# A change to a kernel

A Trainium2 kernel in raw Bass. Each change is traced through the code before it is run; then its result is given, and at the end why.

## The inputs

From the reference program:

~~~python
D_MODEL = 1024
BATCH = 1
SEQ = 512
DEPTH = 2
GRID_W = 64
HEAD_DIM = 64
QBLK = 128
EPS = 1e-6
NEG_INF = -1e30
ROPE_THETA = 10000.0
A_HEADS = 4
A_WIN_R = 8
A_WIN_C = 16
A_COL_BLK = 16
A_KEY_COLS = 32
B_HEADS = 4
B_KV_HEADS = 2
B_WINDOW = 128
T5_BUCKETS = 32
T5_MAX_DIST = 128
C_HEADS = 4
C_KV_HEADS = 2
D_HEADS = 4
D_Q_LORA = 256
D_KV_LORA = 128
D_NOPE = 64
D_ROPE = 32
D_V = 64
N_BRANCH = 4
BRANCH_W = 256
D_FF = ((8 * D_MODEL + 3 * 256 - 1) // (3 * 256)) * 256
A_W = A_HEADS * HEAD_DIM
B_QW = B_HEADS * HEAD_DIM
B_KVW = B_KV_HEADS * HEAD_DIM
C_QW = C_HEADS * HEAD_DIM
C_KVW = C_KV_HEADS * HEAD_DIM
IN_SPLITS = (A_W, A_W, A_W, B_QW, B_KVW, B_KVW, C_QW, C_KVW, C_KVW,
             D_Q_LORA, D_KV_LORA, D_ROPE, N_BRANCH * D_MODEL)
IN_WIDTH = sum(IN_SPLITS)
kernel_name = 'hybrid_gated_encoder_block'
_drawn_inputs = setup_inputs
def setup_inputs(seed: int = 0) -> dict:
    key = jax.random.key(seed)
    ks = jax.random.split(key, 20)
    f32 = jnp.float32
    def nrm(k, shape, scale):
        return jax.random.normal(k, shape, f32) * scale
    def gain(k, shape):
        return 1.0 + 0.05 * jax.random.normal(k, shape, f32)
    return {
        'x': nrm(ks[0], (BATCH, SEQ, D_MODEL), 1.0),
        'w_in': nrm(ks[1], (DEPTH, D_MODEL, IN_WIDTH), D_MODEL ** -0.5),
        'a_rpb': nrm(ks[2], (DEPTH, A_HEADS, 2 * A_WIN_R - 1, 2 * A_WIN_C - 1), 0.5),
        'b_sink': nrm(ks[3], (DEPTH, B_HEADS), 1.0),
        't5_bias': nrm(ks[4], (T5_BUCKETS, B_HEADS), 0.5),
        'c_q_norm': gain(ks[5], (DEPTH, HEAD_DIM)),
        'c_k_norm': gain(ks[6], (DEPTH, HEAD_DIM)),
        'd_q_norm': gain(ks[7], (DEPTH, D_Q_LORA)),
        'd_kv_norm': gain(ks[8], (DEPTH, D_KV_LORA)),
        'd_w_q_up': nrm(ks[9], (DEPTH, D_Q_LORA, D_HEADS * (D_NOPE + D_ROPE)), D_Q_LORA ** -0.5),
        'd_w_kv_up': nrm(ks[10], (DEPTH, D_KV_LORA, D_HEADS * (D_NOPE + D_V)), D_KV_LORA ** -0.5),
        'w_branch': nrm(ks[11], (DEPTH, N_BRANCH, BRANCH_W, D_MODEL), BRANCH_W ** -0.5),
        'w_out': nrm(ks[12], (DEPTH, D_MODEL, D_MODEL), D_MODEL ** -0.5),
        'ln_pre_mix': gain(ks[13], (DEPTH, D_MODEL)),
        'ln_post_mix': gain(ks[14], (DEPTH, D_MODEL)),
        'ln_pre_ffn': gain(ks[15], (DEPTH, D_MODEL)),
        'ln_post_ffn': gain(ks[16], (DEPTH, D_MODEL)),
        'ffn_w_gu': nrm(ks[17], (DEPTH, D_MODEL, 2 * D_FF), D_MODEL ** -0.5),
        'ffn_w_down': nrm(ks[18], (DEPTH, D_FF, D_MODEL), D_FF ** -0.5),
    }
def setup_inputs(seed=0):
    import zlib
    import numpy as np
    out = dict(_drawn_inputs(seed))
    spreads = {}
    factors = {'b_sink': 8.0, 'c_q_norm': 3.47, 'c_k_norm': 3.959, 'd_q_norm': 2.903}
    for name, (base, spread) in spreads.items():
        noise = np.random.default_rng([zlib.crc32(name.encode()), seed]).standard_normal(out[name].shape)
        drawn = base * np.exp(spread * noise) if base else spread * noise
        out[name] = __import__('jax').numpy.asarray(drawn.astype(out[name].dtype))
    for name, factor in factors.items():
        out[name] = (out[name] * factor).astype(out[name].dtype)
    return out
~~~

## The kernel

This version passes the check below. Parts that the changes do not touch are left out, as marked.

~~~python
from contextlib import ExitStack
import numpy as np
import concourse.bass as bass
from concourse import mybir
ALU = mybir.AluOpType
ACT = mybir.ActivationFunctionType
AX = mybir.AxisListType
F32 = mybir.dt.float32
F32R = mybir.dt.float32r
I32 = mybir.dt.int32
P = 128
DM = 1024
KD = DM // P
S = 512
NT = S // P
L = 2
HD = 64
GRID_W, ROWS = 64, 8
# ... lines 19 to 22 left out
QL, KVL, ROPE, DQK = 256, 128, 32, 96
ROPE_THETA = 10000.0
BR = "DABC"
W_IN_AT = dict(Aq=0, Ak=256, Av=512, Bq=768, Bkv=1024, Cq=1280, Ckv=1536, Dlat=1792, gates=2208)
N_LAT = W_IN_AT["gates"] - W_IN_AT["Dlat"]
# ... lines 28 to 43 left out
Y0 = {b: 16 * i + 8 for i, b in enumerate(BR)}
# ... lines 45 to 47 left out
N_MAIN = DOWNM0 + KD
WORK = []
for _b in BR:
    WORK += dict(D=["Dlat0", "Dlat1", "Dlat2"] + [f"Dq{t}" for t in range(NT)] + [f"Dkv{t}" for t in range(NT)],
                 A=["Aq0", "Aq1", "Ak0", "Ak1", "Av0", "Av1"], B=["Bq0", "Bq1", "Bk", "Bv"],
                 C=["Cq0", "Cq1", "Ck", "Cv"])[_b]
    WORK += [("score", _b, h, t) for h in range(4) for t in range(NT)]
WORK_AT = {n: i for i, n in enumerate(WORK)}
N_WORK = len(WORK)
TURN = [("stat", "pre_mix"), ("spread", "pre_mix")]
for _b in BR:
    TURN += dict(D=[("latent", c) for c in range(3)] + [(x, h) for h in range(4) for x in ("Dq", "Dk")],
                 B=["Bv0", "Bv1"], C=[("C", c) for c in range(3)]).get(_b, [])
    TURN += [("prob", _b, h, k) for h in range(4) for k in range(NT)]
for _n in ("post_mix", "pre_ffn", "post_ffn"):
# ... lines 63 to 70 stand in the diff
    SPLIT += dict(D=[("latent", c) for c in range(3)] + [("V", "D", t) for t in range(NT)]
                  + [(x, h) for h in range(4) for x in ("Dq", "Dk")],
                  A=["Aq0", "Aq1", "Ak0", "Ak1"] + [("V", "A", t) for t in range(NT)],
                  B=["Bq0", "Bq1", "Bk"] + [("V", "B", t) for t in range(NT)],
                  C=[("V", "C", t) for t in range(NT)] + [("C", c) for c in range(3)])[_b]
# ... lines 76 to 83 left out
COPY = [f"Dlat{t}" for t in range(NT)] + [f"Dq{t}" for t in range(NT)] + [f"Dk{t}" for t in range(NT)] + ["Cq0", "Cq1", "Ck"]
COPY_AT = {n: i for i, n in enumerate(COPY)}
# ... lines 86 to 102 stand in the diff
def banded(b):
    return b in "AB"
# ... lines 105 to 119 left out
BIAS_X = 512
# ... lines 121 to 124 left out
def at(l, per_layer, n):
    return l * per_layer + n
def view(ap, dims):
    return bass.AP(tensor=ap.tensor, offset=ap.offset, ap=[list(ap.ap[0])] + [list(d) for d in dims])
def program(nc, stream, x_in, const_in, params_in, rpb_in, t5_in, hot_in, out):
# ... lines 130 to 133 left out
    base = (nc.sbuf_base + 31) // 32 * 32
# ... lines 135 to 138 left out
    K = 1024
    x = sb("x", [P, KD, S], F32, 0)
    h_hi = sb("h_hi", [P, KD, S], F32R, 16 * K)
    h_lo = sb("h_lo", [P, KD, S], F32R, 32 * K)
# ... lines 143 to 145 left out
    Z = 96 * K
    gates = sb("gates", [P, KD, S], F32, Z)
    merged = sb("merged", [P, KD, S], F32, Z + 16 * K)
# ... lines 149 to 153 left out
    yt = sb("yt", [P, 2, S], F32, Z + 52 * K)
    QT, KT = Z + 56 * K, Z + 72 * K
# ... lines 156 to 161 left out
    d_tm = sb("d_tm", [P, NT, 416], F32, QT)
    d_sq = sb("d_sq", [P, NT, 384], F32, QT + 6656)
# ... lines 164 to 175 left out
    t5_row = sb("t5_row", [4, BIAS_X], F32, QT + 4 * K)
    V = Z + 88 * K
# ... lines 178 to 187 left out
    r_all = sb("r_all", [P, S], F32, at_params + (4 * N_PARAM + 31) // 32 * 32 + 320)
    def scratch(name, offset):
# ... lines 190 to 196 stand in the diff
        return const[:, CONST[name][0]:CONST[name][1]]
    def param(name, j=0, n=1):
# ... lines 199 to 202 left out
    r_in, r_out, r_tmp = tiny[:, 0:24], tiny[:, 24:48], tiny[:, 48:72]
    r_token = tiny[:, 72:76]
# ... lines 205 to 208 left out
    with ExitStack() as ctx:
        def psum(name):
            return ctx.enter_context(nc.psum_tensor(name, [P, 512], F32))
        def sem(name):
            return ctx.enter_context(nc.semaphore(name))
        main = [psum(f"main{i}") for i in range(2)]
        work = [psum(f"work{i}") for i in range(3)]
        turn = [psum(f"turn{i}") for i in range(2)]
        pv = psum("pv")
# ... lines 218 to 224 left out
        main_done = sem("main_done")
# ... lines 226 to 228 left out
        pv_done = sem("pv_done")
        hi_done = sem("hi_done")
        lo_done = sem("lo_done")
        copied = sem("copied")
# ... lines 233 to 236 left out
        tanh_done = sem("tanh_done")
        y_used = sem("y_used")
        merged_done = sem("merged_done")
        squared = sem("squared")
        kept_done = sem("kept_done")
# ... lines 242 to 248 stand in the diff
        gate_scaled = sem("gate_scaled")
        summed = sem("summed")
        factor_done = sem("factor_done")
        scaled = sem("scaled")
        x_dve = sem("x_dve")
        x_pool = sem("x_pool")
# ... lines 255 to 264 left out
        t5_mm = sem("t5_mm")
        t5_copied = sem("t5_copied")
        t5_ready = sem("t5_ready")
        rpb_sem = sem("rpb_sem")
        rpb_in_place = sem("rpb_in_place")
# ... lines 270 to 276 left out
        def _(sp):
            sp.dma_start(hot[:, :], hot_in).then_inc(t5_loaded, 16)
            sp.dma_start(t5[:, :], t5_in).then_inc(t5_loaded, 16)
            def load(l, n, slot, size):
                sp.wait_ge(piece_split, l * NP_ + n + 1)
                src = stream[bass.ds(l * NP_ + n, 1), :, 0:size].rearrange("a p c -> (a p) c")
                sp.dma_start(raw[:, slot, 0:size], src).then_inc(piece_in[slot], 16)
            sp.dma_start(const[:, :], const_in).then_inc(loaded, 16)
            with sp.Fori(0, L) as l:
# ... lines 286 to 289 left out
                        load(l, 2 * i + s, s, 2048)
                with sp.Fori(DOWN0 // 2, NP_ // 2) as i:
# ... lines 292 to 303 stand in the diff
                pool.sem_inc(waited, 1)
                pool.tensor_scalar(w_hi[:, slot, 0:size], raw[:, slot, 0:size], 1.0, 0.0, ALU.mult, ALU.add).then_inc(piece_hi, 1)
# ... lines 306 to 312 left out
            def free_after(l, n):
# ... lines 314 to 320 left out
                if name.startswith("out"):
                    return main_done, at(l, N_MAIN, WOUT0 + 2 * int(name[3:]) + 2 + 1)
                if name.startswith("gate"):
                    return main_done, at(l, N_MAIN, GATE0[name[4]] + 2 * int(name[5]) + 2 + 1)
# ... lines 325 to 339 stand in the diff
                    for s in range(2):
                        split(l, (2 * i + s, i), s, 2048, (main_done, at(l, N_MAIN, (2 * i + s - OUT0) * 2 + WOUT0 - 2 + 1)))
                for n in (DOWN0, DOWN0 + 1):
                    split(l, n, n % 2, KH * P, (main_done, at(l, N_MAIN, (n - OUT0) * 2 + WOUT0 - 2 + 1)))
# ... lines 344 to 349 stand in the diff
            pe.wait_ge(t5_loaded, 32)
            pe.matmul(work[0][0:4, :], t5[:, :], hot[:, :], start=True, stop=True).then_inc(t5_mm, 1)
            pe.wait_ge(t5_copied, 1)
# ... lines 353 to 359 left out
            def wait_split(l, name):
                pe.wait_ge(lo_done, at(l, N_SPLIT, SPLIT_AT[name] + 1))
# ... lines 362 to 390 left out
            def wait_turn(l, t):
# ... lines 392 to 403 left out
                elif n in ("Bv0", "Bv1"):
                    wait_split(l, ("V", "B", 2 * int(n[2]) + 1))
                else:
                    wait_split(l, n)
            def mean_square(l, name):
                sc, t = scratch_of[name], TURN_AT[("stat", name)]
                wait_turn(l, t)
                def tile(sq, first, last):
                    for tt in range(NT):
                        mm = pe.matmul(turn[t % 2][:, tt:tt + 1], sq[:, P * tt:P * tt + P], mean,
# ... lines 414 to 426 stand in the diff
            def spread(l, name):
                t = TURN_AT[("spread", name)]
                wait_turn(l, t)
                pe.wait_ge(factor_done, at(l, 4, NORMS.index(name) + 1))
# ... lines 431 to 433 left out
            def gate_steps(l, b, point):
                before = GATE_POINTS[b][point - 1] if point else 0
                for s in range(before, GATE_POINTS[b][point]):
                    j, k, which = s // STEPS, s % STEPS // 3, s % 3
                    m = GATE0[b] + j
                    if s % STEPS == 0:
                        wait_main(l, m)
                        if j % 2 == 0:
                            wait_piece(l, PIECE[f"gate{b}{j // 2}"])
                    slot = PIECE[f"gate{b}{j // 2}"] % 2
                    col = 256 * k + P * (j % 2)
                    w = (w_lo if which == 2 else w_hi)[:, slot, col:col + P]
                    mm = pe.matmul(main[m % 2][:, :], w, (h_lo if which == 1 else h_hi)[:, k, :],
                                   start=(s % STEPS == 0), stop=(s % STEPS == STEPS - 1))
                    if s % STEPS == STEPS - 1:
                        mm.then_inc(main_done, 1)
# ... lines 450 to 483 left out
            def head(l, b, h):
                (q_h, q_l), (k_h, k_l) = queries(b, h), keys(b, h)
                for t in range(NT):
                    w = WORK_AT[("score", b, h, t)]
                    ks = window(b, t)
# ... lines 489 to 493 left out
                def turn_prob(k):
# ... lines 495 to 497 left out
                    pe.wait_ge(prob_done, at(l, 64, 16 * BR.index(b) + 4 * h + qs[-1] + 1))
                    for q in qs:
                        a = P * (k - window(b, q)[0])
# ... lines 501 to 506 stand in the diff
                    v = slice(HD * (h % 2), HD * (h % 2) + P)
# ... lines 508 to 510 left out
                    if h % 2 == 1 and k == NT - 1:
                        mm.then_inc(pv_done, 1)
# ... lines 513 to 522 left out
                turn_prob(3)
# ... lines 524 to 529 stand in the diff
                for d in range(KD):
                    m = Y0[b] + d
# ... lines 532 to 538 left out
                    mm.then_inc(main_done, 1)
            with pe.Fori(0, L) as l:
# ... lines 541 to 556 left out
                gate_steps(l, "D", 0)
                spread(l, "pre_mix")
                gate_steps(l, "D", 1)
# ... lines 560 to 562 left out
                gate_steps(l, "D", 2)
# ... lines 564 to 580 left out
                gate_steps(l, "D", 3)
# ... lines 582 to 586 left out
                        gate_steps(l, "D", 4 + 2 * h + i)
# ... lines 588 to 596 left out
                for j in range(2):
# ... lines 598 to 604 stand in the diff
                for j in range(2):
# ... lines 606 to 609 left out
                pe.wait_ge(feature_done, at(l, len(FEATURE), FEATURE.index("Bv") + 1))
                for j in range(2):
# ... lines 612 to 618 stand in the diff
                by_token(l, "Cq0", PIECE["Cq"], (0, 1), 0, 256, 256)
# ... lines 620 to 623 left out
                gate_steps(l, "C", 0)
# ... lines 625 to 630 stand in the diff
                    head(l, "C", h)
                branch_out(l, "C")
                with pe.Fori(0, 2) as i:
                    for s in range(2):
                        pe.wait_ge(piece_split, l * NP_ + 2 * i + (OUT0 + s + 3))
                        for j in range(2):
                            m = 2 * s + j
                            if m < 2:
                                pe.wait_ge(y_used, at(l, 4 * KD, 3 * KD + 6 + m + 1))
                            pe.wait_ge(kept_done, l * 2 * KD + 4 * i + m + 1)
                            for k in range(KD):
                                if m == 0:
                                    wait_split(l, ("merged", k))
                                a = 256 * k + P * j
                                mm = three(main[m % 2][:, :], w_hi[:, s, a:a + P], w_lo[:, s, a:a + P],
                                           h_hi[:, k, :], h_lo[:, k, :], k == 0, k == KD - 1)
# ... lines 647 to 656 stand in the diff
                            a = 256 * k + P * j
                            mm = three(ffn_bank[s][j][:, :], w_hi[:, s, a:a + P], w_lo[:, s, a:a + P],
                                       h_hi[:, k, :], h_lo[:, k, :], k == 0, k == KD - 1)
# ... lines 660 to 671 stand in the diff
                        gate_up(i, s, (0,))
                        gate_up(i, s, (1,))
# ... lines 674 to 689 left out
        def _(act):
# ... lines 691 to 696 left out
            def wait_work_done(l, name):
                act.wait_ge(work_done, at(l, N_WORK, WORK_AT[name] + 1))
            copies = iter(COPY)
            def copy(l, name, dst, src):
                assert next(copies) == name
                act.activation(dst, src, ACT.Copy).then_inc(copied, 1)
            def keep(l, name):
                i, sc, kept = NORMS.index(name), scratch_of[name], kept_of[name]
                m0 = WOUT0 if name == "post_mix" else DOWNM0
# ... lines 706 to 727 stand in the diff
                for j in gate_tiles(b, point):
                    act.wait_ge(gate_scaled, at(l, 4 * KD, KD * BR.index(b) + j + 1))
                    act.activation(gates[:, j, :], gates[:, j, :], ACT.Tanh, scale=0.5).then_inc(tanh_done, 1)
            def value_parts(l, b, t, src, scale=1.0):
                hi(l, ("V", b, t), value_place(v_hi, b, t), src, scale)
            def head(l, b, h):
# ... lines 734 to 750 left out
                if h % 2:
                    act.wait_ge(pv_done, at(l, 9, 1 + 2 * BR.index(b) + h // 2 + 1))
                    dst, src = o_hi[:, h // 2, :], pv[:, :]
# ... lines 754 to 759 stand in the diff
            act.wait_ge(t5_copied, 1)
            act.dma_start(t5_first, t5_row[:, :]).then_inc(t5_sem, 16)
            act.wait_ge(loaded, 16)
            with act.Fori(0, L) as l:
# ... lines 764 to 768 left out
                mixer_input(l)
# ... lines 770 to 785 stand in the diff
                gate_tanh(l, "D", 0)
# ... lines 787 to 851 left out
                for j in range(3):
                    wait_turn_done(l, ("C", j))
                    src = turn[TURN_AT[("C", j)] % 2][:, :]
                    if j < 2:
# ... lines 856 to 861 stand in the diff
                    act.wait_ge(merged_done, at(l, 3 * KD, 2 * KD + d + 1))
                    hi(l, ("merged", d), h_hi[:, d, :], merged[:, d, :], 0.5)
                keep(l, "post_mix")
                ffn_input(l)
                with act.Fori(0, KF // 2) as i:
                    for s in range(2):
                        act.wait_ge(ffn_scaled, l * KF + 2 * i + s + 3)
                        act.activation(ffn_t[:, s, :], ffn_g[:, s, :], ACT.Tanh, scale=0.5).then_inc(ffn_tanh, 1)
                        act.wait_ge(ffn_full, l * KF + 2 * i + s + 1)
                        act.sem_inc(waited, 1)
                        act.activation(act_hi[:, bass.ds(2 * i + s, 1), :].rearrange("p a s -> p (a s)"), ffn_g[:, s, :],
                                       ACT.Copy).then_inc(hi_done, 1)
                keep(l, "post_ffn")
        @block.vector
# ... lines 876 to 886 stand in the diff
                ins.then_inc(chain, 1)
# ... lines 888 to 890 left out
            def lo(l, name, dst, src, part, scale=None, after=None):
                assert next(splits) == name
                dve.wait_ge(hi_done, at(l, N_SPLIT, SPLIT_AT[after or name] + 1))
                if scale is None:
                    dve.tensor_tensor(dst, src, part.bitcast(F32), ALU.subtract).then_inc(lo_done, 1)
                else:
                    dve.scalar_tensor_tensor(out=dst, in0=src, scalar=scale, in1=part.bitcast(F32),
                                             op0=ALU.mult, op1=ALU.subtract).then_inc(lo_done, 1)
            def feature_tile(l, name, in_order=False):
                n = FEATURE.index(name)
                dve.wait_ge(work_done, at(l, N_WORK, WORK_AT[name] + 1))
                dst, src, factors = feature[:, n % 4, :], work[WORK_AT[name] % 3][:, :], r_all[:, :]
                if in_order:
                    dst, src, factors = in_sequence(dst), in_blocks(src), in_blocks(factors)
                dve.tensor_tensor(dst, src, factors, ALU.mult).then_inc(feature_done, 1)
            def gate_scale(l, b, point):
                for j in gate_tiles(b, point):
                    if j == 0 and b != BR[0]:
                        dve.wait_ge(y_used, at(l, 4 * KD, KD * BR.index(b)))
                    m = GATE0[b] + j
                    dve.wait_ge(main_done, at(l, N_MAIN, m + 2))
                    dve.tensor_tensor(gates[:, j, :], main[m % 2][:, :], r_all[:, :], ALU.mult).then_inc(gate_scaled, 1)
            def root(l, n, last=None):
                v, y, t = r_in[:, 0:n], r_out[:, 0:n], r_tmp[:, 0:n]
                step(l, dve.tensor_scalar(y.bitcast(I32), v.bitcast(I32), -0.5, float(0x5F3759DF), ALU.mult, ALU.add))
                for i in range(3):
# ... lines 917 to 919 left out
                    if i == 2 and last is not None:
                        e.then_inc(last, 1)
# ... lines 922 to 928 stand in the diff
                    dve.wait_ge(squared, at(l, 4 * KD, KD * i + d + 1))
# ... lines 930 to 936 stand in the diff
                dve.wait_ge(turn_done, at(l, N_TURN, t + 1))
                step(l, dve.tensor_scalar(r_in[:, 0:NT], turn[t % 2][:, 0:NT], EPS, None, ALU.add))
# ... lines 939 to 944 left out
                return turn[TURN_AT[("spread", name)] % 2][:, :]
# ... lines 946 to 951 stand in the diff
            def output_factor(l, name):
# ... lines 953 to 960 stand in the diff
                    dve.tensor_tensor(x[:, d, :], x[:, d, :], kept[:, d, :], ALU.add).then_inc(x_dve, 1)
            def wait_work_done(l, name):
                dve.wait_ge(work_done, at(l, N_WORK, WORK_AT[name] + 1))
            def value_parts(l, b, t, src, scale=None):
                last = dict(A=t | 1, B=t | 1, D=t).get(b, NT - 1)
                lo(l, ("V", b, t), value_place(v_lo, b, t), src, value_place(v_hi, b, t), scale, after=("V", b, last))
            def window_bias(l, h):
                a, blocks = 0, ((1, 2), (0, 3), (0, 2))
                for v, (b0, nb) in enumerate(blocks):
                    src = view(rpb[:, h, 16 * b0:], [[16, nb], [RPB_ROW, ROWS], [1, 16]])
                    mask = view(c("maskA")[:, 48 * v + 16 * b0:], [[16, nb], [0, ROWS], [1, 16]])
                    dst = bias_a[:, h % 2, a:a + nb * P].rearrange("p (b r c) -> p b r c", r=ROWS, c=16)
                    step(l, dve.tensor_tensor(dst, src, mask, ALU.add))
                    a += nb * P
            def head(l, b, h):
# ... lines 976 to 1014 left out
                if h % 2:
                    j = h // 2
                    dst, src, part = o_lo[:, j, :], pv[:, :], o_hi[:, j, :]
# ... lines 1018 to 1049 stand in the diff
                cos, sin = (c(n).rearrange("p (t c) -> p t c", t=NT) for n in ("cosD", "sinD"))
                k1, k2 = d_tm[:, :, 384:400], d_tm[:, :, 400:416]
# ... lines 1052 to 1082 left out
                gate_outputs(l, "D")
                for n, (dst, part, scale) in enumerate(((qa_lo[:, 0, :], qa_hi[:, 0, :], HD ** -0.5), (qa_lo[:, 1, :], qa_hi[:, 1, :], HD ** -0.5),
# ... lines 1085 to 1090 stand in the diff
                    for a in range(2):
                        src = work[WORK_AT[f"Av{t // 2}"] % 3][:, 256 * (t % 2) + P * a:256 * (t % 2) + P * a + P]
                        e = dve.scalar_tensor_tensor(out=value_place(v_lo, "A", t)[:, a], in0=src.rearrange("p (c d) -> p c d", d=HD),
# ... lines 1094 to 1102 stand in the diff
                for n, (dst, part, scale) in enumerate(((qa_lo[:, 0, :], qa_hi[:, 0, :], HD ** -0.5), (qa_lo[:, 1, :], qa_hi[:, 1, :], HD ** -0.5),
                                                        (ka_lo[:, 0, :], ka_hi[:, 0, :], None))):
# ... lines 1105 to 1140 left out
                for j in range(3):
                    src = turn[TURN_AT[("C", j)] % 2][:, :]
                    if j < 2:
# ... lines 1144 to 1156 stand in the diff
                token_factor(l, "pre_ffn")
                step(l, dve.tensor_copy(r_ffn[:, :], factor("pre_ffn")))
                dve.sem_inc(waited, 1)
                with dve.Fori(0, KF // 2) as i:
                    for s in range(2):
                        n = l * KF + 2 * i + s
                        gate_bank, up_bank = ffn_bank[s]
                        dve.wait_ge(main_done, l * N_MAIN + 4 * i + (GUM0 + 2 * s + 2))
# ... lines 1165 to 1167 left out
                        dve.scalar_tensor_tensor(out=ffn_g[:, s, :], in0=ffn_t[:, s, :], scalar=1.0, in1=ffn_g[:, s, :],
                                                 op0=ALU.add, op1=ALU.mult).then_inc(ffn_gate, 1)
                        dve.wait_ge(ffn_gate, n + 1)
                        dve.wait_ge(main_done, l * N_MAIN + 4 * i + (GUM0 + 2 * s + 3))
                        dve.tensor_tensor(ffn_t[:, s, :], up_bank[:, :], r_ffn[:, :], ALU.mult).then_inc(ffn_up, 1)
                        dve.wait_ge(ffn_up, n + 3)
                        dve.scalar_tensor_tensor(out=ffn_g[:, s, :], in0=ffn_g[:, s, :], scalar=0.5, in1=ffn_t[:, s, :],
                                                 op0=ALU.mult, op1=ALU.mult).then_inc(ffn_full, 1)
                        dve.wait_ge(hi_done, l * N_SPLIT + 2 * i + (ACT0 + s + 1))
                        j = bass.ds(2 * i + s, 1)
# ... lines 1178 to 1185 stand in the diff
        k, n = w.shape
        return w.reshape(k // P, P, n).transpose(1, 0, 2).reshape(P, -1)
# ... lines 1188 to 1253 left out
def kernel(x, w_in, a_rpb, b_sink, t5_bias, c_q_norm, c_k_norm, d_q_norm, d_kv_norm, d_w_q_up, d_w_kv_up,
# ... lines 1255 to 1282 left out
    args = [nc.dram_tensor(n, a.shape, F32, kind="ExternalInput").ap() for n, a in arrays.items()]
    args.append(nc.dram_tensor("out", (P, KD, S), F32, kind="ExternalOutput").ap())
# ... lines 1285 to 1289 left out
~~~

## The check

Each version is built for the chip and then run in the instruction-level simulator with its race detector on. The run must end, and the outputs must be finite and agree with the reference within bounds. A version can fail by a data race, a semaphore race, a deadlock, NaN or inf, wrong values, a read of memory that it has not written, or a refusal by the build. The simulator fills memory that was never written with NaN and refuses most reads of bytes that still belong to an earlier tile. The race detector takes semaphore waits and drains, with what follows from them, as order. Queue order serves between TensorE's matmuls and transposes, except in the row-tile case below; on another engine it does not order a compute instruction's write after an earlier compute instruction's read, whatever the distance. It also counts as data races, when nothing orders them, two engines on one PSUM bank and 32-partition quadrant, reads included; two matmuls from different row tiles of one tiling mode into one bank and quadrant; and two Pool instructions in which different Q7 cores both read or both write the same 16 partitions, the cores being counted from each operand's start partition. A wait on an engine's compute instruction covers its earlier compute instructions. Most reads of SBUF or PSUM bytes last written under another tensor's name are refused, padding included.

## Change 1, to the kernel above

~~~diff
--- before.py
+++ after.py
@@ -63,8 +63,9 @@
     TURN += [("stat", _n), ("spread", _n)]
 TURN_AT = {n: i for i, n in enumerate(TURN)}
 N_TURN = len(TURN)
-X_BY_DVE = 3
-N_X = X_BY_DVE + KD
+MIX_DVE, FFN_DVE = 3, 5
+N_X = MIX_DVE + KD
+X0 = KD - FFN_DVE
 NORMS = ["pre_mix", "post_mix", "pre_ffn", "post_ffn"]
 SPLIT = [("h", "pre_mix", d) for d in range(KD)]
 for _b in BR:
@@ -86,17 +87,19 @@
 N_COPY = len(COPY)
 FEATURE = ["Aq0", "Aq1", "Ak0", "Ak1", "Bq0", "Bq1", "Bk", "Bv"]
 STEPS = 3 * KD
-GATE_BEFORE = dict(D=[24, 48, 48, 72, 73, 75, 76, 78, 79, 81, 82, 84], A=[0], B=[0], C=[72])
+GATE_BEFORE = dict(D=[24, 48, 48, 72, 73, 75, 76, 78, 79, 81, 82, 84], A=[0], B=[0], C=[58, 63, 67, 72])
 def gate_points(b):
+    a_b = (9, 9, 9, 9, 3, 3, 3, 3, 0), (8, 8, 8, 8, 3, 3, 2, 2, 6)
+    heads, last = dict(A=a_b, B=a_b, D=((3, 3, 3, 6, 3, 3, 2, 4, 0), (3, 3, 2, 5, 2, 2, 2, 2, 6)),
+                       C=((3, 3, 3, 8, 3, 3, 3, 4, 0), (3, 3, 3, 5, 3, 2, 2, 3, 6)))[b]
     points = list(GATE_BEFORE[b])
-    for _ in range(4):
-        for n in dict(A=(9, 9, 9, 9, 3, 3, 3, 3), B=(9, 9, 9, 9, 3, 3, 3, 3), D=(3, 3, 3, 6, 3, 3, 2, 4), C=(3, 3, 3, 8, 3, 3, 3, 4))[b]:
-            points.append(points[-1] + n)
+    for n in 3 * heads + last:
+        points.append(points[-1] + n)
     assert points[-1] == 8 * STEPS
     return points
 GATE_POINTS = {b: gate_points(b) for b in BR}
 def gate_point(b, h, n):
-    return len(GATE_BEFORE[b]) + 8 * h + n
+    return len(GATE_BEFORE[b]) + 9 * h + n
 def gate_tiles(b, point):
     before = GATE_POINTS[b][point - 1] if point else 0
     return range(before // STEPS, GATE_POINTS[b][point] // STEPS)
@@ -190,7 +193,7 @@
         return dict(sq=sb(f"sq_{name}", [P, 2, S], F32, offset), sum=sb(f"sum_{name}", [P, S], F32, offset + 4 * K))
     norm_z, norm_h = scratch("z", Z + 16 * K), scratch("h", 32 * K)
     norm_f = dict(sq=sb("sq_f", [P, KD, S], F32, Z + 40 * K), sum=sb("sum_f", [P, S], F32, Z + 56 * K))
-    scratch_of = dict(pre_mix=norm_z, post_mix=norm_z, pre_ffn=norm_f, post_ffn=norm_h)
+    scratch_of = dict(pre_mix=norm_f, post_mix=norm_z, pre_ffn=norm_f, post_ffn=norm_h)
     kept_h = sb("kept_h", [P, KD, S], F32, 16 * K)
     kept_of = dict(post_mix=gates, post_ffn=kept_h)
     def c(name):
@@ -242,7 +245,7 @@
         recip_done = sem("recip_done")
         params_in_place = sem("params_in_place")
         lat_half = sem("lat_half")
-        sq_added = sem("sq_added")
+        lat_squared = sem("lat_squared")
         token_ready = sem("token_ready")
         mix_factor = sem("mix_factor")
         feature_done = sem("feature_done")
@@ -292,12 +295,15 @@
                     for s in range(2):
                         load(l, 2 * i + s, s, KH * P)
             for d in range(0, KD, 2):
-                sp.wait_ge(x_dve, L * N_X + d + 2)
+                sp.wait_ge(x_dve, at(L, N_X, X0 + min(d + 2, FFN_DVE)))
+                if d + 2 > FFN_DVE:
+                    sp.wait_ge(x_pool, at(L, KD, d + 2 - FFN_DVE))
                 sp.dma_start(out[:, d:d + 2, :], x[:, d:d + 2, :]).then_inc(stored, 16)
             sp.wait_ge(stored, 16 * KD // 2)
         @block.gpsimd
         def _(pool):
             pool.sem_inc(piece_split, 2)
+            pool.sem_inc(x_pool, X0)
             def split(l, n, slot, size, freed):
                 pool.wait_ge(piece_in[slot], l * (8 * NP_) + (n // 2 if isinstance(n, int) else n[1]) * 16 + 16)
                 pool.wait_ge(*freed)
@@ -325,15 +331,9 @@
                 return main_done, at(l, N_MAIN, Y0[name[6]] + KD + 1)
             with pool.Fori(0, L) as l:
                 split(l, 0, 0, PIECES[0][1], (main_done, at(l, N_MAIN, 1)))
-                sq, total = norm_z["sq"], norm_z["sum"][:, :]
-                for d in range(1, KD):
-                    if d > 1:
-                        pool.wait_ge(sq_added, at(l, KD - 1, d - 1))
-                    pool.wait_ge(squared, at(l, 4 * KD, d + 1))
-                    pool.tensor_tensor(total, sq[:, 0, :] if d == 1 else total, sq[:, d % 2, :], ALU.add).then_inc(sq_added, 1)
                 for n in range(1, GU0 + 2):
                     split(l, n, n % 2, PIECES[n][1], free_after(l, n - 2) if n >= 2 else (main_done, at(l, N_MAIN, 1)))
-                for d in range(X_BY_DVE, KD):
+                for d in range(MIX_DVE, KD):
                     pool.wait_ge(scaled, at(l, 2 * KD, d + 1))
                     pool.tensor_tensor(x[:, d, :], x[:, d, :], gates[:, d, :], ALU.add).then_inc(x_pool, 1)
                 with pool.Fori(GU0 // 2 + 1, DOWN0 // 2) as i:
@@ -344,6 +344,9 @@
                 with pool.Fori(DOWN0 // 2 + 1, NP_ // 2) as i:
                     split(l, (2 * i, i), 0, KH * P, (down_half, l * KD + i - DOWN0 // 2))
                     split(l, (2 * i + 1, i), 1, KH * P, (main_done, at(l, N_MAIN, DOWNM0 + i - DOWN0 // 2 + 1)))
+                for i, d in enumerate(range(FFN_DVE, KD)):
+                    pool.wait_ge(scaled, at(l, 2 * KD, KD + i + 1))
+                    pool.tensor_tensor(x[:, d, :], x[:, d, :], kept_h[:, d, :], ALU.add).then_inc(x_pool, 1)
         @block.tensor
         def _(pe):
             pe.sem_inc(main_done, 1)
@@ -414,13 +417,13 @@
                                        start=first and tt == 0, stop=last, skip_group_check=True)
                     return mm
                 if name == "pre_mix":
-                    pe.wait_ge(sq_added, at(l, KD - 1, KD - 1))
+                    pe.wait_ge(summed, at(l, 4 * KD - 2, KD))
                     tile(sc["sum"][:, :], True, True).then_inc(turn_done, 1)
                 elif name == "pre_ffn":
-                    pe.wait_ge(summed, at(l, 3 * KD - 2, 2 * KD - 1))
+                    pe.wait_ge(summed, at(l, 4 * KD - 2, 3 * KD - 1))
                     tile(sc["sum"][:, :], True, True).then_inc(turn_done, 1)
                 else:
-                    pe.wait_ge(summed, at(l, 3 * KD - 2, KD - 1 if name == "post_mix" else 3 * KD - 2))
+                    pe.wait_ge(summed, at(l, 4 * KD - 2, 2 * KD - 1 if name == "post_mix" else 4 * KD - 2))
                     tile(sc["sum"][:, :], True, False)
                     pe.wait_ge(squared, at(l, 4 * KD, KD * (NORMS.index(name) + 1)))
                     tile(sc["sq"][:, 1, :], False, True).then_inc(turn_done, 1)
@@ -501,6 +504,8 @@
                         mm = pe.transpose(turn[t % 2][:, P * q:P * q + P], prob[:, q, a:a + P], ident)
                     mm.then_inc(turn_done, 1)
                 def values(k):
+                    if h == 0 and k == 0:
+                        wait_split(l, ("V", b, NT - 1))
                     qs = [q for q in range(NT) if k in window(b, q)]
                     a, z = P * qs[0], P * (qs[-1] + 1)
                     wait_split(l, ("prob", b, h, k))
@@ -524,6 +529,7 @@
                 gate_steps(l, b, gate_point(b, h, 7))
                 values(2)
                 values(3)
+                gate_steps(l, b, gate_point(b, h, 8))
             def branch_out(l, b):
                 n = PIECE[f"branch{b}"]
                 wait_piece(l, n)
@@ -598,7 +604,7 @@
                     by_token(l, f"Av{j}", PIECE["Av"], (2 * j, 2 * j + 1), 0, 256, 256)
                 for h in range(4):
                     if h == 0:
-                        wait_split(l, ("V", "A", NT - 1))
+                        wait_split(l, "Ak1")
                     head(l, "A", h)
                 branch_out(l, "A")
                 wait_piece(l, PIECE["Bq"])
@@ -612,7 +618,7 @@
                     turn_tiles(l, f"Bv{j}", [feature[:, 3, P * t:P * t + P] for t in (2 * j, 2 * j + 1)])
                 for h in range(4):
                     if h == 0:
-                        wait_split(l, ("V", "B", NT - 1))
+                        wait_split(l, "Bk")
                     head(l, "B", h)
                 branch_out(l, "B")
                 wait_piece(l, PIECE["Cq"])
@@ -625,6 +631,7 @@
                 for j in range(3):
                     pe.wait_ge(c_ready, at(l, 1, 1))
                     turn_tiles(l, ("C", j), [c_tm[:, t, P * j:P * j + P] for t in range(NT)])
+                    gate_steps(l, "C", 1 + j)
                 for h in range(4):
                     if h == 0:
                         wait_split(l, ("C", 2))
@@ -647,10 +654,10 @@
                             mm.then_inc(main_done, 1)
                 mean_square(l, "post_mix")
                 spread(l, "post_mix")
-                def gate_up(i, s, js, first=False):
-                    for j in js:
+                def gate_up(i, s, js, ks=range(KD), first=False):
+                    for j in js if ks[0] == 0 else ():
                         pe.wait_ge(ffn_up if j else ffn_scaled, l * KF + 2 * i + s + 1)
-                    for k in range(KD):
+                    for k in ks:
                         if first:
                             wait_split(l, ("h", "pre_ffn", k))
                         for j in js:
@@ -660,12 +667,14 @@
                             if k == KD - 1:
                                 mm.then_inc(main_done, 1)
                 wait_piece(l, GU0)
-                gate_up(0, 0, (0, 1), True)
+                gate_up(0, 0, (0, 1), first=True)
                 wait_piece(l, GU0 + 1)
-                gate_up(0, 1, (0,))
+                gate_up(0, 1, (0,), range(2))
                 mean_square(l, "pre_ffn")
-                gate_up(0, 1, (1,))
+                gate_up(0, 1, (0,), range(2, KD))
+                gate_up(0, 1, (1,), range(1))
                 spread(l, "pre_ffn")
+                gate_up(0, 1, (1,), range(1, KD))
                 with pe.Fori(1, KF // 2) as i:
                     for s in range(2):
                         pe.wait_ge(piece_split, l * NP_ + 2 * i + (GU0 + s + 3))
@@ -706,22 +715,22 @@
                 for d in range(KD):
                     act.wait_ge(main_done, at(l, N_MAIN, m0 + d + 2))
                     if d >= 2:
-                        act.wait_ge(summed, at(l, 3 * KD - 2, (0 if name == "post_mix" else 2 * KD - 1) + d - 1))
+                        act.wait_ge(summed, at(l, 4 * KD - 2, (KD if name == "post_mix" else 3 * KD - 1) + d - 1))
                     act.activation(sc["sq"][:, d % 2, :], main[d % 2][:, :], ACT.Square).then_inc(squared, 1)
                     act.activation(kept[:, d, :], main[d % 2][:, :], ACT.Copy, scale=param(name, d)).then_inc(kept_done, 1)
             def mixer_input(l):
                 for d in range(KD):
-                    act.wait_ge(x_dve, at(l, N_X, d + 1))
+                    act.wait_ge(x_dve, at(l, N_X, X0 + d + 1 if d < FFN_DVE else N_X))
+                    if d >= FFN_DVE:
+                        act.wait_ge(x_pool, at(l, KD, d - FFN_DVE + 1))
                     hi(l, ("h", "pre_mix", d), h_hi[:, d, :], x[:, d, :], param("pre_mix", d))
-                    if d >= 2:
-                        act.wait_ge(sq_added, at(l, KD - 1, max(1, d - 2)))
-                    act.activation(norm_z["sq"][:, d % 2, :], x[:, d, :], ACT.Square).then_inc(squared, 1)
+                    act.activation(norm_f["sq"][:, d, :], x[:, d, :], ACT.Square).then_inc(squared, 1)
             def ffn_input(l):
                 for d in range(KD):
-                    if d < X_BY_DVE:
-                        act.wait_ge(x_dve, at(l, N_X, KD + d + 1))
+                    if d < MIX_DVE:
+                        act.wait_ge(x_dve, at(l, N_X, N_X + d + 1))
                     else:
-                        act.wait_ge(x_pool, at(l, KD - X_BY_DVE, d - X_BY_DVE + 1))
+                        act.wait_ge(x_pool, at(l, KD, X0 + d - MIX_DVE + 1))
                     hi(l, ("h", "pre_ffn", d), h_hi[:, d, :], x[:, d, :], param("pre_ffn", d))
                     act.activation(norm_f["sq"][:, d, :], x[:, d, :], ACT.Square).then_inc(squared, 1)
             def gate_tanh(l, b, point):
@@ -754,6 +763,7 @@
                     if b == "B":
                         dst, src = in_blocks(dst), in_sequence(src)
                     hi(l, ("o", b, h // 2), dst, src)
+                gate_tanh(l, b, gate_point(b, h, 8))
             act.sem_inc(kept_done, 2)
             for d in range(0, KD, 2):
                 act.dma_start(x[:, d:d + 2, :], x_in[:, d:d + 2, :]).then_inc(x_loaded[d // 2], 16)
@@ -770,16 +780,16 @@
                 act.wait_ge(t5_sem, 16 * l + 16)
                 act.dma_start(t5_line, bass.AP(tensor=t5_first.tensor, offset=0, ap=[[0, P], [1, 4 * BIAS_X]])).then_inc(t5_sem, 16)
                 act.wait_ge(token_ready, at(l, 1, 1))
-                for t in range(NT):
-                    if t < 3:
-                        wait_work_done(l, f"Dlat{t}")
-                    else:
-                        act.wait_ge(pv_done, at(l, 9, 1))
-                    bank, r = (work[t] if t < 3 else pv), r_token[:, t:t + 1]
-                    act.activation(d_sq[:, t, 0:QL], bank[:, 0:QL], ACT.Square, scale=r, accum_out=r_in[:, t:t + 1])
-                    act.activation(d_sq[:, t, QL:384], bank[:, QL:384], ACT.Square, scale=r, accum_out=r_in[:, NT + t:NT + t + 1])
+                act.wait_ge(pv_done, at(l, 9, 1))
+                banks = work + [pv]
+                for t in range(NT):
+                    r = r_token[:, t:t + 1]
+                    act.activation(d_sq[:, t, 0:QL], banks[t][:, 0:QL], ACT.Square, scale=r, accum_out=r_in[:, t:t + 1])
+                    e = act.activation(d_sq[:, t, QL:384], banks[t][:, QL:384], ACT.Square, scale=r, accum_out=r_in[:, NT + t:NT + t + 1])
+                e.then_inc(lat_squared, 1)
+                for t in range(NT):
                     assert next(copies) == f"Dlat{t}"
-                    act.activation(d_tm[:, t, :], bank[:, 0:N_LAT], ACT.Copy, scale=r).then_inc(copied, 1)
+                    act.activation(d_tm[:, t, :], banks[t][:, 0:N_LAT], ACT.Copy, scale=r_token[:, t:t + 1]).then_inc(copied, 1)
                 act.wait_ge(t5_sem, 16 * l + 32)
                 act.dma_start(bias_b[:, :, :], bass.AP(tensor=t5_line.tensor, offset=P - 1,
                                                        ap=[[4 * BIAS_X - 1, P], [BIAS_X, 4], [1, 384]])).then_inc(t5_ready, 16)
@@ -856,6 +866,8 @@
                         hi(l, ("C", j), qa_hi[:, j, :], src, HD ** -0.5)
                     else:
                         hi(l, ("C", j), ka_hi[:, 0, :], src)
+                for j in range(3):
+                    gate_tanh(l, "C", 1 + j)
                 for h in range(4):
                     head(l, "C", h)
                 for d in range(KD):
@@ -876,11 +888,12 @@
         def _(dve):
             dve.sem_inc(ffn_scaled, 2)
             dve.sem_inc(ffn_up, 2)
+            dve.wait_ge(t5_mm, 1)
+            dve.tensor_copy(t5_row[:, :], work[0][0:4, :]).then_inc(t5_copied, 1)
+            dve.sem_inc(x_dve, X0)
             for d in range(KD):
                 dve.wait_ge(x_loaded[d // 2], 16)
                 dve.sem_inc(x_dve, 1)
-            dve.wait_ge(t5_mm, 1)
-            dve.tensor_copy(t5_row[:, :], work[0][0:4, :]).then_inc(t5_copied, 1)
             dve.wait_ge(loaded, 16)
             steps = [0]
             def step(l, ins):
@@ -922,7 +935,7 @@
                     else:
                         step(l, e)
             def sum_squares(l, name, tiles):
-                base = dict(post_mix=0, pre_ffn=KD - 1, post_ffn=2 * KD - 1)[name]
+                base = dict(pre_mix=0, post_mix=KD, pre_ffn=2 * KD - 1, post_ffn=3 * KD - 1)[name]
                 i, sc = NORMS.index(name), scratch_of[name]
                 ring = sc["sq"].shape[1]
                 for d in range(tiles):
@@ -930,7 +943,7 @@
                     if d == 0:
                         dve.tensor_copy(sc["sum"][:, :], sc["sq"][:, 0, :]).then_inc(summed, 1)
                     else:
-                        dve.wait_ge(summed, at(l, 3 * KD - 2, base + d))
+                        dve.wait_ge(summed, at(l, 4 * KD - 2, base + d))
                         dve.tensor_tensor(sc["sum"][:, :], sc["sum"][:, :], sc["sq"][:, d % ring, :], ALU.add).then_inc(summed, 1)
             def token_factor(l, name, keep=None):
                 t = TURN_AT[("stat", name)]
@@ -946,6 +959,7 @@
             def mixer_input(l):
                 for d in range(KD):
                     lo(l, ("h", "pre_mix", d), h_lo[:, d, :], x[:, d, :], h_hi[:, d, :], param("pre_mix", d))
+                sum_squares(l, "pre_mix", KD)
                 token_factor(l, "pre_mix", r_token)
                 dve.tensor_copy(r_all[:, :], factor("pre_mix")).then_inc(mix_factor, 1)
                 dve.wait_ge(mix_factor, at(l, 1, 1))
@@ -953,8 +967,8 @@
                 sum_squares(l, name, KD - 1)
                 dve.wait_ge(kept_done, at(l, 2 * KD, KD * (name == "post_ffn") + KD + 2))
                 token_factor(l, name)
-            def add_output(l, name, d, add):
-                n, kept = KD * (name == "post_ffn") + d + 1, kept_of[name]
+            def add_output(l, name, d, i, add):
+                n, kept = KD * (name == "post_ffn") + i + 1, kept_of[name]
                 dve.tensor_tensor(kept[:, d, :], kept[:, d, :], factor(name), ALU.mult).then_inc(scaled, 1)
                 if add:
                     dve.wait_ge(scaled, at(l, 2 * KD, n))
@@ -1018,32 +1032,37 @@
                     if b == "B":
                         dst, src, part = in_blocks(dst), in_sequence(src), in_blocks(part)
                     lo(l, ("o", b, j), dst, src, part)
+                gate_scale(l, b, gate_point(b, h, 8))
             def gate_outputs(l, b):
-                for d in range(KD + (b == BR[-1])):
-                    if d < KD:
-                        m = Y0[b] + d
-                        dve.wait_ge(main_done, at(l, N_MAIN, m + 2))
-                        dve.wait_ge(tanh_done, at(l, 4 * KD, KD * BR.index(b) + d + 1))
-                        dst = merged[:, d, :] if b == BR[0] else yt[:, d % 2, :]
-                        if b != BR[0] and d >= 2:
-                            dve.wait_ge(merged_done, at(l, 3 * KD, KD * (BR.index(b) - 1) + d - 1))
-                        dve.scalar_tensor_tensor(out=dst, in0=gates[:, d, :], scalar=1.0, in1=main[m % 2][:, :],
-                                                 op0=ALU.add, op1=ALU.mult).then_inc(y_used, 1)
-                        if b != BR[0]:
-                            dve.wait_ge(y_used, at(l, 4 * KD, KD * BR.index(b) + d + 1))
-                            dve.tensor_tensor(merged[:, d, :], merged[:, d, :], yt[:, d % 2, :], ALU.add).then_inc(merged_done, 1)
-                    if b == BR[-1] and d:
-                        lo(l, ("merged", d - 1), h_lo[:, d - 1, :], merged[:, d - 1, :], h_hi[:, d - 1, :], 0.5)
+                def merged_lo(d):
+                    lo(l, ("merged", d), h_lo[:, d, :], merged[:, d, :], h_hi[:, d, :], 0.5)
+                for d in range(KD):
+                    m = Y0[b] + d
+                    dve.wait_ge(main_done, at(l, N_MAIN, m + 2))
+                    dve.wait_ge(tanh_done, at(l, 4 * KD, KD * BR.index(b) + d + 1))
+                    dst = merged[:, d, :] if b == BR[0] else yt[:, d % 2, :]
+                    if b != BR[0] and d >= 2:
+                        dve.wait_ge(merged_done, at(l, 3 * KD, KD * (BR.index(b) - 1) + d - 1))
+                    dve.scalar_tensor_tensor(out=dst, in0=gates[:, d, :], scalar=1.0, in1=main[m % 2][:, :],
+                                             op0=ALU.add, op1=ALU.mult).then_inc(y_used, 1)
+                    if b != BR[0]:
+                        dve.wait_ge(y_used, at(l, 4 * KD, KD * BR.index(b) + d + 1))
+                        dve.tensor_tensor(merged[:, d, :], merged[:, d, :], yt[:, d % 2, :], ALU.add).then_inc(merged_done, 1)
+                    if b == BR[-1] and d >= KD - 2:
+                        merged_lo(d - (KD - 2))
+                for d in range(2, KD) if b == BR[-1] else ():
+                    merged_lo(d)
             with dve.Fori(0, L) as l:
                 dve.wait_ge(params_in_place, 16 * l + 16)
+                mixer_input(l)
                 for part in (v_hi, v_lo):
                     dve.memset(part[:, :, :, HD:2 * HD].rearrange("p a b c -> p (a b) c").bitcast(F32), 0.0).then_inc(v_clear, 1)
-                mixer_input(l)
                 gate_scale(l, "D", 0)
-                dve.wait_ge(copied, at(l, N_COPY, COPY_AT["Dlat3"] + 1))
+                dve.wait_ge(lat_squared, at(l, 1, 1))
                 dve.tensor_scalar(r_in[:, 0:NT], r_in[:, 0:NT], 1.0 / QL, EPS, ALU.mult, ALU.add)
                 step(l, dve.tensor_scalar(r_in[:, NT:2 * NT], r_in[:, NT:2 * NT], 1.0 / KVL, EPS, ALU.mult, ALU.add))
                 root(l, 2 * NT)
+                dve.wait_ge(copied, at(l, N_COPY, COPY_AT["Dlat3"] + 1))
                 for i, (lo_c, hi_c) in enumerate(((0, QL), (QL, QL + KVL))):
                     dve.tensor_tensor(d_tm[:, :, lo_c:hi_c], d_tm[:, :, lo_c:hi_c],
                                       view(r_out[:, NT * i:], [[1, NT], [0, hi_c - lo_c]]), ALU.mult).then_inc(latents, 1)
@@ -1085,6 +1104,8 @@
                                                         (ka_lo[:, 0, :], ka_hi[:, 0, :], None), (ka_lo[:, 1, :], ka_hi[:, 1, :], None))):
                     feature_tile(l, FEATURE[n])
                     lo(l, FEATURE[n], dst, feature[:, n, :], part, scale)
+                dve.wait_ge(rpb_in_place, 128 * l + 128)
+                window_bias(l, 0)
                 for t in range(NT):
                     assert next(splits) == ("V", "A", t)
                     dve.wait_ge(hi_done, at(l, N_SPLIT, SPLIT_AT[("V", "A", t | 1)] + 1))
@@ -1094,9 +1115,9 @@
                                                      scalar=r_token[:, t:t + 1], in1=value_place(v_hi, "A", t)[:, a].bitcast(F32),
                                                      op0=ALU.mult, op1=ALU.subtract)
                     e.then_inc(lo_done, 1)
-                dve.wait_ge(rpb_in_place, 128 * l + 128)
-                for h in range(4):
-                    window_bias(l, h)
+                for h in range(4):
+                    if h:
+                        window_bias(l, h)
                     head(l, "A", h)
                 gate_outputs(l, "A")
                 dve.wait_ge(t5_ready, 16 * l + 16)
@@ -1144,13 +1165,15 @@
                         lo(l, ("C", j), qa_lo[:, j, :], src, qa_hi[:, j, :], HD ** -0.5)
                     else:
                         lo(l, ("C", j), ka_lo[:, 0, :], src, ka_hi[:, 0, :])
+                for j in range(3):
+                    gate_scale(l, "C", 1 + j)
                 for h in range(4):
                     head(l, "C", h)
                 gate_outputs(l, "C")
                 output_factor(l, "post_mix")
                 for d in range(KD + 2):
                     if d < KD:
-                        add_output(l, "post_mix", d, d < X_BY_DVE)
+                        add_output(l, "post_mix", d, d, d < MIX_DVE)
                     if d >= 2:
                         lo(l, ("h", "pre_ffn", d - 2), h_lo[:, d - 2, :], x[:, d - 2, :], h_hi[:, d - 2, :], param("pre_ffn", d - 2))
                 sum_squares(l, "pre_ffn", KD)
@@ -1178,8 +1201,9 @@
                         dve.tensor_tensor(act_lo[:, j, :].rearrange("p a s -> p (a s)"), ffn_g[:, s, :],
                                           act_hi[:, j, :].rearrange("p a s -> p (a s)").bitcast(F32), ALU.subtract).then_inc(lo_done, 1)
                 output_factor(l, "post_ffn")
-                for d in range(KD):
-                    add_output(l, "post_ffn", d, True)
+                for i, d in enumerate([*range(FFN_DVE, KD), *range(FFN_DVE)]):
+                    add_output(l, "post_ffn", d, i, d < FFN_DVE)
+                dve.sem_inc(x_dve, X0)
                 dve.sem_inc(chain, N_CHAIN - steps[0])
 def weight_stream(w_in, w_q, w_kv, w_branch, w_out, w_gu, w_down):
     def piece(w):
~~~

### Trace

1. Hunks in order.
 - Constants: X_BY_DVE becomes MIX_DVE=3 and FFN_DVE=5, so N_X=11 and X0=3.
 - Gate points: nine per head, and C gets four points before its heads.
 - `scratch_of["pre_mix"]`: norm_z becomes norm_f (sq at Z+40K to Z+56K, sum at Z+56K to Z+58K).
 - Semaphores: sq_added is replaced by lat_squared.
 - SP: output waits on x_dve and x_pool.
 - Pool: x_pool seeded, square sums removed, three FFN adds appended.
 - PE: `summed` targets, V waits moved into `values`, gate point 8, C points, `gate_up` split by k.
 - ACT: mixer input, latent squares before copies, gate tanh.
 - DVE: t5 copy moved up, x_dve seeded, pre_mix sums, latent waits, window_bias(0) moved, `merged_lo` order, post_ffn order 5,6,7,0..4, closing `sem_inc(x_dve, X0)`.

2. Gate arithmetic. A and B: heads 9·4+3·4+0=48, three times 144; last 32+10+6=48; total 192=8·24. D: 84 + 3·27 + (3+3+2+5+2+2+2+2+6=27) = 192. C: 72 + 3·30 + (3+3+3+5+3+2+2+3+6=30) = 192. The assertion holds. In head 3 the last step goes from 186 to 192, so tile 7 falls at point 8. `gate_steps`, `gate_tanh` and `gate_scale` all gain that point. D tiles cross at 96 (h0, n3), 120 (h1, n2), 144 (h2, n1), 168 (h3, n0), as the old figures placed them; C likewise. The calls for n=0..7 on ACT and DVE are left out.

3. C's early points 58, 63, 67, 72: point 0 now finishes tiles 0 and 1, and point 3 finishes tile 2. Can PE, ACT and DVE block each other there? PE starts tile 2 at step 48 inside point 0 and runs on after each `turn_tiles`. DVE scales it after the three C lo parts, ACT after the three hi parts. Neither part needs tile 2, so no cycle appears.

4. `summed`: 8+7+8+7=30=4·KD−2. Bases are 0, 8, 15, 23. PE waits for 8, 15, 23, 30. ACT's ring of two in `keep` waits 8+d−1 or 23+d−1: at d=2 that is the first tile's sum. Layer 1 adds 30 to each. Nothing refers to sq_added in the printed lines any longer.

5. Removed block: Pool's waits on `squared` and sq_added go. DVE's `sum_squares` now waits `squared` at KD·0+d+1, and norm_f's ring is 8 deep, so ACT needs no ring wait. PE reads sum_f after `summed` 8. Operands are SBUF F32 on DVE, which is legal.

6. Does norm_f hit live bytes? d_tm starts at QT=Z+56K, on sum_f. Its first writes follow `token_ready`, which follows the factor and so PE's reading of sum_f. t5_row is at Z+60K, clear of sum_f's 2 KiB. In layer 1 the squares start after x_dve of post_ffn, which follows PE's down products and the `turn_done` wait of `token_factor`; earlier FFN users have finished. At the start, any t5 operands placed there are covered: `dve.wait_ge(t5_mm, 1)` now precedes every x_dve increment. The layout of Z+40K to Z+52K is left out.

7. x_pool: seeded 3, then 5 mix adds and 3 FFN adds, 8 per layer. `ffn_input` at d=3, l=0 waits 3+1=4, the first add; d=7 waits 8. Layer 1 mixer at d=5 waits 9, the ninth being x[5]. SP waits 17 for x[5] and 19 at the end; totals after layer 1 are 3+16=19. Exact.

8. x_dve: seed 3 and eight loads give 11. Layer 0: mix 14, FFN 19, seed 22. Mixer l=1: d=0 waits 15, d=4 waits 19, d≥5 waits 22. SP: 27, 29, 30, 30; the run ends at 33. Counts agree.

9. Can the closing `dve.sem_inc(x_dve, X0)` overtake the add for d=4? The wait on `scaled` before that add covers the d=3 add, so 18 is certain in layer 0, while the add that makes 19 may be in flight. The Trainium skill classes semaphore operations as sequencer instructions and warns that such an increment may fire before an engine instruction completes; on the chip 18+3 could meet ACT's 19, or in layer 1 29+3 SP's 30. Under the check, a wait on an engine's compute instruction covers its earlier compute instructions, and every x_dve increment comes from the DVE queue. An ACT wait of 19 reached through that increment therefore takes the d=4 add as earlier. By that rule it closes, though it remains the thinnest point.

10. Reordered FFN adds: DVE scales 5, 6, 7 as counts KD+1..KD+3; Pool waits KD+i+1 with d=5+i, matching tiles. ACT overwrites kept_h through h_hi[d] only after that tile's add: x_dve for d<5, x_pool for d≥5. DVE's `lo` of x[5..7] follows `hi_done`, hence Pool's write through ACT.

11. Latents: `pv_done` is issued by PE after the earlier Dlat banks, so one wait replaces three `work_done` waits. lat_squared sits on the last Square, after all accumulators; DVE then edits r_in while ACT only copies with r_token. The d_tm multiply still waits `copied` for Dlat3.

12. V waits: for A, scores may begin after Ak1. Banks of Av0 and Av1 are those of scores t=1 and t=2. The bank wait inside `head` is left out. Products with V are guarded by `wait_split(l, ("V", b, NT - 1))` at h=0, k=0, and lo_done is monotone. DVE runs window_bias(0) before V lo without needing PE; the rpb load's own waits are left out.

13. `gate_up`: j=0 uses k 0..1 then 2..7; j=1 uses 0 then 1..7. Waits occur once at ks[0]==0, start only at k=0, and main_done at k=7, in the old order. The pre_ffn factor does not depend on those products, so `spread` can come earlier.

14. `merged_lo`: order 0, 1 inside the loop, then 2..7, matching SPLIT. At d=6 the needed hi part depends only on merged_done of tile 0. The gate products have finished reading the gate inputs by then.

15. Weighing: every printed count closes and no cycle or wrong tile index was found. The riskiest new access is ACT or SP reading x[:,4,:] next to the closing seed, closed by the check's in-engine coverage. The other exposure is score banks on waits not printed. The forecast is a pass, with a semaphore race as the main alternative.

Verdict before the run: it passes the check (chance of passing: 64 in 100).

### Result

The version failed with a semaphore race.

~~~text
SemaphoreRace: Activation (I-4873) waits for semaphore $138 x_dve >= 19, which can be met by DVE (I-8596) (incremented it to 19) and also by DVE (I-8597) (incremented it to 22): on hardware the wait may pass after either.
~~~

## Trying a fix

Step 9 found this place and closed it wrongly. ACT's wait for 19 counts the d=4 add, I-8596; the closing `sem_inc(x_dve, X0)`, I-8597, reaches 22 and is ordered after neither that add nor the wait. A DVE wait for the add must precede it; layer 1's 30 needs the same.

~~~diff
--- before.py
+++ after.py
@@ -1204,4 +1204,5 @@
                 for i, d in enumerate([*range(FFN_DVE, KD), *range(FFN_DVE)]):
                     add_output(l, "post_ffn", d, i, d < FFN_DVE)
+                dve.wait_ge(x_dve, at(l, N_X, X0 + N_X + FFN_DVE))
                 dve.sem_inc(x_dve, X0)
                 dve.sem_inc(chain, N_CHAIN - steps[0])
~~~

The new wait asks for 3+11+5=19 in layer 0 and 30 in layer 1, exactly the counts after the last FFN add, so the increment by 3 is ordered behind every increment that ACT or SP counted. All those increments come from earlier DVE instructions, so no deadlock is added, and the totals stay. What remains is a second fault in layer 1, where norm_f and the new Pool adds meet reused memory behind lines not printed. Chance of passing: 80 in 100.

The patched version passed the check.

The run bears out the missing order and the one-line cure; the patched version was not run on a chip. It cures the fault, and the whole change stays. The DVE queue now holds until its last FFN add has finished before it seeds `x_dve` for the next layer. The same line covers SP's waits for 30. The second fault in layer 1 that the try spoke of did not show: the check found nothing else, though only for the hunks together. A DVE wait for the add was also not the only cure: an order of the increment behind the waits of ACT and SP would have satisfied the rule too.

## Why change 1 failed

An increment that a wait did not count but that could meet it in place of one it counted is safe only behind that wait or behind the increments it counted. The Trainium skill's PSUM page states that a sequencer instruction waits only for earlier engine instructions to be dispatched. By that rule ACT on a chip may read `x[:, 4, :]` without its addition. Before the change `x_dve` had no end-of-layer seed: after the eight bare increments for the loads it rose only by increments attached to adds.

The trace in hindsight. Step 9 had the right numbers and then dismissed the fault: "An ACT wait of 19 reached through that increment therefore takes the d=4 add as earlier." It stretched the rule that a wait on an engine's compute instruction covers its earlier compute instructions to a bare `dve.sem_inc`, although the same step had cited the skill's warning about such increments.

Step 10's claim that ACT overwrites `kept_h` "only after that tile's add" falls with it for d=4: ACT's wait can pass through the seed, and `h_hi`, which lies at the same 16 KiB offset as `kept_h`, can then be written while the add still reads it. Step 15 repeats the error by calling the access "closed by the check's in-engine coverage".

Step 8's counts hold, and the patched version keeps them. Step 7 stands, because `pool.sem_inc(x_pool, X0)` runs once, ahead of every `x_pool` add.

To carry over. When a change adds an increment to a semaphore, check for each wait that does not count it that it is ordered after that wait or after the increments that the wait counted. A place later in the same queue does not give a bare `sem_inc` that order behind an increment attached to an engine instruction: a wait can be met by it while the engine instruction before it still runs.
